# A change to a kernel

A Trainium2 kernel in Tile. Each change is traced through the code before it is run; then its result is given, and at the end why.

## The inputs

From the reference program:

~~~python
D_MODEL = 2048
BATCH = 1
SEQ = 512
DEPTH = 1
CTX_LEN = 256
GRID_W = 64
HEAD_DIM = 128
ATT_W = (3 * D_MODEL) // 4
N_Q_HEADS = ATT_W // HEAD_DIM
N_KV_HEADS = 4
Q_PER_KV = N_Q_HEADS // N_KV_HEADS
KV_W = N_KV_HEADS * HEAD_DIM
FNET_W = D_MODEL // 4
N_FNET_GROUPS = 4
FNET_GROUP = FNET_W // N_FNET_GROUPS
ROPE_THETA = 10000.0
ROPE_AXIS_DIM = HEAD_DIM // 2
ROPE_NFREQ = ROPE_AXIS_DIM // 2
Q_BLOCK = 128
EPS = 1e-6
OFF_Q = 0
OFF_K = OFF_Q + ATT_W
OFF_V = OFF_K + KV_W
OFF_ZA = OFF_V + KV_W
OFF_UB = OFF_ZA + ATT_W
OFF_ZB = OFF_UB + FNET_W
OFF_GA = OFF_ZB + FNET_W
OFF_GB = OFF_GA + D_MODEL
IN_W = OFF_GB + D_MODEL
R_ZA = 0
R_UB = OFF_UB - OFF_ZA
R_ZB = OFF_ZB - OFF_ZA
R_GA = OFF_GA - OFF_ZA
R_GB = OFF_GB - OFF_ZA
kernel_name = "hybrid_gqa_fnet_gated_dit_block"
_drawn_inputs = setup_inputs
def setup_inputs(seed: int = 0) -> dict:
    key = jax.random.key(seed)
    ks = jax.random.split(key, 16)
    f32 = jnp.float32
    nrm = lambda k, shape, s: jax.random.normal(k, shape, f32) * s
    return {
        "x": nrm(ks[0], (BATCH, SEQ, D_MODEL), 1.0),
        "c": nrm(ks[1], (BATCH, D_MODEL), 1.0),
        "ctx": nrm(ks[2], (BATCH, CTX_LEN, D_MODEL), 1.0),
        "c_ctx": nrm(ks[3], (D_MODEL,), 1.0),
        "w_ada": nrm(ks[4], (DEPTH, D_MODEL, 3 * D_MODEL), D_MODEL ** -0.5),
        "b_ada": nrm(ks[5], (DEPTH, 3 * D_MODEL), 0.01),
        "norm_g": 1.0 + nrm(ks[6], (DEPTH, D_MODEL), 0.01),
        "w_in": nrm(ks[7], (DEPTH, D_MODEL, IN_W), D_MODEL ** -0.5),
        "q_norm_g": 1.0 + nrm(ks[8], (DEPTH, HEAD_DIM), 0.01),
        "k_norm_g": 1.0 + nrm(ks[9], (DEPTH, HEAD_DIM), 0.01),
        "w_proj_a": nrm(ks[10], (DEPTH, ATT_W, D_MODEL), ATT_W ** -0.5),
        "w_proj_b": nrm(ks[11], (DEPTH, FNET_W, D_MODEL), FNET_W ** -0.5),
        "w_out": nrm(ks[12], (DEPTH, D_MODEL, D_MODEL), D_MODEL ** -0.5),
        "final_g": 1.0 + nrm(ks[13], (D_MODEL,), 0.01),
    }
def setup_inputs(seed=0):
    import zlib
    import numpy as np
    out = dict(_drawn_inputs(seed))
    spreads = {}
    factors = {'ctx': 5.043,
     'b_ada': 8.0,
     'norm_g': 8.0,
     'q_norm_g': 8.0,
     'k_norm_g': 8.0,
     'final_g': 5.567}
    for name, (base, spread) in spreads.items():
        noise = np.random.default_rng([zlib.crc32(name.encode()), seed]).standard_normal(out[name].shape)
        drawn = base * np.exp(spread * noise) if base else spread * noise
        out[name] = __import__('jax').numpy.asarray(drawn.astype(out[name].dtype))
    for name, factor in factors.items():
        out[name] = (out[name] * factor).astype(out[name].dtype)
    return out
~~~

## The kernel

This version passes the check below. Parts that the changes do not touch are left out, as marked.

~~~python
from contextlib import ExitStack
import numpy as np
import concourse.bass as bass
import concourse.tile as tile
from concourse import mybir
from concourse._compat import with_exitstack
from concourse.masks import make_identity
F32 = mybir.dt.float32
F32R = mybir.dt.float32r
ACT = mybir.ActivationFunctionType
ALU = mybir.AluOpType
AX = mybir.AxisListType
PSUM = bass.MemoryType.PSUM
DRAM = bass.MemoryType.DRAM
P = 128
D = 2048
T = 512
C = 256
KK = D // P
HD = 128
NH = 12
NKV = 4
GQ = NH // NKV
NKEY = T + C
KT = NKEY // P
EPS = 1e-6
GRID = 64
THETA = 10000.0
O_Q, O_K, O_V, O_ZA, O_UB, O_ZB, O_GA, O_GB, IN_W = 0, 1536, 2048, 2560, 4096, 4608, 5120, 7168, 9216
START = [O_UB + P * i for i in range(4)] + [O_ZB + P * i for i in range(4)] + [O_Q, O_Q + P]
NS = len(START)
GROUPS = [(0, 1), (1, 1), (2, 2), (4, 4), (8, 4), (12, 4)]
RAW = 4
HL, MORE_HL = 3, 2
FORMS = ("Z5", "S2", "S3", "S4")
CHAIN = ((0, 0), (0, 1), (1, 1), (1, 0))
PRODUCTS = (("P1", "A11", 0, "a"), ("Q5", "Z5", 1, "b"), ("P2", "A12", ((1, 0),), "a"), ("Q6", "S2", 2, "b"),
            ("P7", "S3", ((0, 1), (1, 1)), "c"), ("Q3", "S4", ((1, 1),), "b"), ("Q4", "A22", 3, "c"))
ONE_GROUP = ("P1", "Q5", "P2", "Q6", "P7", "Q3", "Q4")
OUT_GROUP = ("P1", "P2", "Q5", "Q6", "P7", "Q3", "Q4")
BY_DVE_GATES, BY_DVE_OUT = (1,), ()
CHUNKS = (0, 2, 1, 3)
BRANCH_A, BRANCH_B = (0, 1, 2, 3, 4, 5), (6, 7)
def between(g, name, pc):
    f = {"P1": "Z5", "P2": "S2", "Q6": "S3", "P7": "S4"}.get(name)
    return [(f, pc - 1)] if f and g == 0 and pc in (1, 2) else []
XCH = [(0, 2), (2, 2), (4, 4), (8, 4), (12, 2), (14, 2)]
def start_pieces():
    off, r = 0, []
    for kb, nk in GROUPS:
        per = 8 // nk
        new = [(kb, nk, t, min(per, NS - t)) for t in range(0, NS, per)]
        new += [(kb + i, min(2, nk), -1, 4) for i in range(0, nk, 2)]
        for p in new:
            cols = p[1] * p[3] * P
            r.append((off, cols) + p)
            off += cols * P
    return r
@with_exitstack
def block_kernel(ctx, tc, xT, ctxT, x, c_row, w_ss, w_gate, vecs, qkg, rope, dft_c, dft_s,
                 w_start, w_kv, w_m, w_g, w_pab, w_o, final_g, out):
    nc = tc.nc
    sb = lambda name, bufs=1, side="left": ctx.enter_context(tc.tile_pool(name=name, bufs=bufs, side=side))
    def region(name, side="left", **kw):
        st = ExitStack()
        return st, st.enter_context(tc.tile_pool(name=name, bufs=1, side=side, **kw))
    const = sb("const")
    hm = sb("hm", KK)
    wp = sb("wp")
    bst, bpool = region("bpool", "right")
    q01 = bpool.tile([P, 2, T], F32, name="q01")
    rc = bpool.tile([P, C], F32, name="rc")
    dsc = ctx.enter_context(tc.tile_pool(name="dsc", bufs=1, space=DRAM))
    gs = dsc.tile([KK, P], F32, name="gs")
    yb_d = dsc.tile([2, 4, P, 2, 512], F32, name="yb_d")
    b_d = dsc.tile([2, P, 2, T], F32, name="b_d")
    at_d = dsc.tile([NH // 2, P, 2, T], F32, name="at_d")
    f_d = dsc.tile([4, P, 8, 256], F32, name="f_d")
    g_d = dsc.tile([2, 2, 4, P, 1024], F32, name="g_d")
    pss, ps = region("ps", None, space=PSUM)
    cnt = [0]
    def uid(s):
        cnt[0] += 1
        return f"{s}{cnt[0]}"
    turns = {}
    def slot(pool, shape, dt=F32):
        n = turns[pool] = turns.get(pool, -1) + 1
        return pool.tile([P] + list(shape), dt, tag=f"s{n % KK}", bufs=1, name=uid("s"))
    def hm_tile(shape, dt, name):
        return slot(hm, shape[1:], dt)
    def bank(shape=(P, 512)):
        return ps.tile(list(shape), F32, tag="b1", bufs=4, name=uid("pb"))
    def bank2():
        return ps.tile([P, 1024], F32, tag="b2", bufs=2, name=uid("pd"))
    def split_from(src, hi, lo):
        nc.scalar.activation(hi, src, ACT.Copy)
        nc.vector.tensor_tensor(lo, src, hi.bitcast(F32), op=ALU.subtract)
    todo, ahead = [], []
    chain, left = [], [0] * 4
    raw_pools, hl_pools = [(wp, RAW, "raw", RAW)], [wp] * HL
    class Piece:
        def __init__(self, key, parts, cols, n, kind="wp", stage=None, pc=0, nxt=None, dst=None):
            self.key, self.parts, self.cols, self.n, self.kind = key, parts, cols, n, kind
            self.stage, self.pc, self.nxt, self.dst = stage, pc, nxt, dst
            self.raws, self.out, self.aside = [], None, False
    def stream(key, src, *a, **k):
        todo.append(Piece(key, src if isinstance(src, list) else [src], *a, **k))
    def start_load():
        e = todo[0]
        used = [p for a in ahead for p, _ in a.raws]
        free = [p for p in raw_pools for _ in range(p[1] - used.count(p))]
        if len(e.parts) > len(free) or e.stage == 0 and (not chain or left[e.pc]):
            return False
        todo.pop(0)
        for p, src in zip(free, e.parts):
            raw = p[0].tile([P, 1024], F32, tag=p[2], bufs=p[3], name=uid("wr"))[:, : e.cols]
            nc.sync.dma_start(raw, src)
            e.raws.append((p, raw))
        if e.stage == 0:
            nc.sync.dma_start(chain[e.pc], e.first)
            left[e.pc] = 1
        ahead.append(e)
        return True
    def load_more():
        while todo and len(ahead) < 8 and start_load():
            pass
    class Halves:
        def __init__(self, parts):
            self.parts = parts
        def __getitem__(self, i):
            return self.parts[i[1]]
    def hl_tiles():
        hl_pools.append(hl_pools.pop(0))
        pool = hl_pools[-1]
        if isinstance(pool, tuple):
            return [slot_tile(p, (1024,), F32R) for p in pool]
        if isinstance(pool, int):
            return [Halves([pairs[2 * pool + k][i][:, :, 256:] for k in range(2)]) for i in range(2)]
        return [pool.tile([P, 1024], F32R, tag=t, bufs=hl_pools.count(pool), name=uid("w" + t)) for t in ("hi", "lo")]
    def split_piece(e):
        if e.out is not None or e.kind == "raw":
            return
        raws = [r for _, r in e.raws]
        src = raws.pop(0) if e.stage is None else chain[e.pc]
        for r in raws:
            nc.vector.tensor_tensor(src, src, r, op=ALU.add)
        hi, lo = e.dst() if e.dst else hl_tiles()
        if isinstance(hi, Halves):
            for k in range(2):
                split_from(src[:, 512 * k : 512 * k + 512].rearrange("p (a c) -> p a c", a=2), hi.parts[k], lo.parts[k])
        else:
            hi, lo = hi[:, : e.cols], lo[:, : e.cols]
            split_from(src, hi, lo)
        if e.nxt is not None:
            nc.gpsimd.dma_start(src, e.nxt, accum_op=ALU.add)
        if e.stage == 3:
            left[e.pc] = 0
        r = lambda t: t if isinstance(t, Halves) else t.rearrange("p (n m) -> p n m", n=e.n)
        e.out = (r(hi), r(lo))
    def get(key):
        load_more()
        turn = [e for e in ahead if not e.aside]
        assert turn[0].key == key, (turn[0].key, key)
        for e in turn[: len(hl_pools)]:
            split_piece(e)
        load_more()
        e = turn[0]
        ahead.remove(e)
        free.extend(p[0::2] for p, _ in e.raws if p in retired)
        return e.raws[0][1] if e.kind == "raw" else e.out
    def get_aside(key):
        while not any(e.key == key for e in ahead):
            assert start_load(), key
        e = next(e for e in ahead if e.key == key)
        ahead.remove(e)
        return e.raws[0][1]
    free, retired, home = [], [], {}
    def slot_tile(p, shape, dt):
        return p[0].tile([P] + list(shape), dt, tag=p[1], bufs=1, name=uid("s"))
    def take(shape, dt=F32, pool=None):
        p = next((p for p in free if p[0] is pool), free[0])
        free.remove(p)
        t = slot_tile(p, shape, dt)
        home[id(t)] = p, t
        return t
    def give(*ts):
        free.extend(home.pop(id(t))[0] for t in ts)
    def mm3(o, ah, al, bh, bl, start, stop, cont=False):
        nc.tensor.matmul(o, ah, bh, start=start, stop=False, skip_group_check=cont)
        nc.tensor.matmul(o, ah, bl, start=False, stop=False, skip_group_check=cont)
        nc.tensor.matmul(o, al, bh, start=False, stop=stop, skip_group_check=cont)
    ident = const.tile([P, P], F32, name="ident")
    make_identity(nc, ident)
    ones = const.tile([P, P], F32, name="ones")
    nc.vector.memset(ones, 1.0)
    mhalf = const.tile([P, 16], F32, name="mhalf")
    nc.vector.memset(mhalf, -0.5)
    eps_t = const.tile([P, 1], F32, name="eps_t")
    nc.vector.memset(eps_t, EPS)
    small = const.tile([P, 6 * KK], F32, name="small")
    nc.sync.dma_start(small, vecs)
    cvt, bada, ng = small[:, : 2 * KK], small[:, 2 * KK : 5 * KK], small[:, 5 * KK :]
    bsc1 = const.tile([P, KK], F32, name="bsc1")
    nc.vector.tensor_scalar(bsc1, bada[:, KK : 2 * KK], 1.0, None, op0=ALU.add)
    shift = const.tile([P, KK, 2], F32, name="shift")
    gain = const.tile([P, KK, 2], F32, name="gain")
    gcol = const.tile([P, KK], F32, name="gcol")
    gparts = const.tile([P, 2 * KK], F32, name="gparts")
    pairs = []
    hhi = [None] * KK
    hlo = [None] * KK
    for p in start_pieces():
        stream(("start", p), w_start[p[0] : p[0] + P * p[1]].rearrange("(p c) -> p c", p=P), p[1], p[2 + 1])
# ... lines 214 to 219 left out
    def stream_m(i):
        for h in range(2):
            stream(("m", i, h), w_m[i, h], 1024, 8)
    stream_m(10)
    fills = []
    for h in range(NH):
        if h + 2 < NH:
            fills.append(h)
        if h + 1 < NH:
            fills.append(11 + h)
    for i in fills:
        stream_m(i)
    s_tiles = []
    def tiles():
        s_tiles.extend(take((1024,), F32R, fm) for _ in range(2))
        return s_tiles[-2:]
    def stream_product(name, g, w, by_dve):
        what = next(p[2] for p in PRODUCTS if p[0] == name)
        for pc in range(4):
            key = (name, g, pc)
            if isinstance(what, tuple):
                stream(key, [w[a, b, pc] for a, b in what], 1024, 2)
            else:
                part = lambda i: w[CHAIN[i][0], CHAIN[i][1], pc]
                stream(key, [part(what)] if what in by_dve else [], 1024, 2, stage=what, pc=pc,
                       nxt=part(what + 1) if what < 3 and what + 1 not in by_dve else None)
                todo[-1].first = part(0)
    flat = lambda v: v.rearrange("p t c -> p (t c)")
    DONE = {"P2": (0, 0), "P7": (1, 1), "Q3": (0, 1), "Q4": (1, 0)}
# ... lines 249 to 253 left out
    for g in range(4):
        for name in ONE_GROUP:
            stream_product(name, g, w_g[g], BY_DVE_GATES)
            if g >= 2 and name in DONE:
                half, c = DONE[name]
                stream(("yb", half, 2 * (g % 2) + c), flat(yb_d[half, 2 * (g % 2) + c]), 1024, 2, "raw")
    S = {}
    for n, j in enumerate(CHUNKS):
        for pc in BRANCH_A:
            if n == 0:
                stream(("src", pc), flat(at_d[pc]), 1024, 2, dst=tiles)
            stream(("pab", j, pc), w_pab[j, pc], 1024, 2)
    for name in OUT_GROUP:
        stream_product(name, 4, w_o[1], BY_DVE_OUT)
        if name in DONE:
            half, c = DONE[name]
            stream(("x", half, 2 + c), flat(x[half, 2 + c]), 1024, 1, "raw")
    for name in ONE_GROUP:
        stream_product(name, 5, w_o[0], BY_DVE_OUT)
        half, c = {"P2": (0, 0), "P7": (1, 1), "Q3": (1, 0)}.get(name, (0, 0))
        if name == "Q3":
            stream(("x", 0, 1), flat(x[0, 1]), 1024, 1, "raw")
            todo.insert(len(todo) - 5, todo.pop())
        if name in ("P2", "P7", "Q3"):
            stream(("x", half, c), flat(x[half, c]), 1024, 1, "raw")
    bbst, bbpool = region("bb", "right")
    bb = bbpool.tile([P, 4, T], F32, name="bb")
    pst, ppool = region("part", "right")
    part = ppool.tile([P, NS - 2, T], F32, name="part")
    vals = ppool.tile([P, 4, T], F32, name="vals")
    pt = lambda i: part[:, i, :] if i < NS - 2 else q01[:, i - NS + 2, :]
    pa, pap = region("pa", "right")
    xt = pap.tile([P, KK, T], F32, name="xt")
    def wada_load(kb, h):
        w = pap.tile([P, 8, 256], F32, tag="wada", bufs=4, name=uid("wa"))
        (nc.gpsimd if kb > 1 else nc.sync).dma_start(w, w_ss[kb, :, 8 * h : 8 * h + 8, :])
        return w
    for a, n in XCH:
        nc.sync.dma_start(xt[:, a : a + n, :], xT[:, a : a + n, :])
    c2 = pap.tile([P, KK, 32], F32, name="c2")
    nc.vector.memset(c2, 0.0)
    rt = pap.tile([P, 1], F32, name="rt")
    ce = pap.tile([P, 2 * KK], F32, name="ce")
    nc.scalar.activation(ce, cvt, ACT.Exp, scale=-1.0)
    nc.scalar.activation(rt, ce[:, 0:1], ACT.Sqrt)
    nc.vector.tensor_scalar(ce, ce, 1.0, None, op0=ALU.add)
    nc.vector.reciprocal(ce, ce)
    nc.vector.tensor_tensor(c2[:, :, 0:2].rearrange("p k j -> p j k"),
                            cvt.rearrange("p (j k) -> p j k", j=2),
                            ce.rearrange("p (j k) -> p j k", j=2), op=ALU.mult)
    def squares(srcs, n, r, new, run=None):
        acc = bank2()
        for q in range(0, KK, 2):
            a, b = new(), new()
            for t, src in zip((a, b), srcs(q)):
                if run is None and t is b and q in (4, 8, 10):
                    nc.vector.tensor_tensor(t, src, src, op=ALU.mult)
                else:
                    nc.scalar.activation(t, src, ACT.Square)
            nc.vector.tensor_tensor(a, a, b, op=ALU.add)
            if run is None:
                nc.tensor.matmul(acc[:, :n], ones, a, start=q == 0, stop=q == KK - 2)
            elif q == 0:
                nc.vector.tensor_copy(run, a)
            else:
                nc.vector.tensor_tensor(run, run, a, op=ALU.add)
        if run is not None:
            nc.tensor.matmul(acc[:, :n], ones, run, start=True, stop=True)
        nc.scalar.activation(r, acc[:, :n], ACT.Sqrt, bias=eps_t[:, 0:1], scale=1.0 / D)
        nc.vector.reciprocal(r, r)
    wada = {(0, h): wada_load(0, h) for h in range(2)}
    while todo and len(ahead) < 3:
        start_load()
    wada.update({(1, h): wada_load(1, h) for h in range(2)})
    def make_h(hi, lo, src, rr, kb, j, pool, n):
        tmp = pool.tile([P, n], F32, tag="htmp", bufs=2, name=uid("ht"))
        nc.vector.scalar_tensor_tensor(tmp, src, gain[:, kb, j : j + 1], rr, op0=ALU.mult, op1=ALU.mult)
        nc.scalar.activation(hi, tmp, ACT.Identity, bias=shift[:, kb, j : j + 1])
        nc.vector.scalar_tensor_tensor(lo, tmp, shift[:, kb, j : j + 1], hi.bitcast(F32),
                                       op0=ALU.add, op1=ALU.subtract)
    def matvec(acc, pieces):
        kk = 0
        for w in pieces:
            for k in range(w.shape[1]):
                j = kk % 4
                nc.tensor.matmul(acc[32 * j : 32 * j + 32, :256], c2[:, kk, :], w[:, k, :],
                                 start=kk < 4, stop=kk >= KK - 4)
                kk += 1
    def columns(acc, kb):
        o = pap.tile([P, 256], F32, tag="ada_o", bufs=2, name=uid("ado"))
        nc.scalar.copy(o, acc[:, :256])
        sp = acc[:, 512:768]
        for i in range(2):
            nc.tensor.transpose(sp[:, P * i : P * i + P], o[:, P * i : P * i + P], ident)
        if kb == 0:
            warm(5, o)
        r = pap.tile([P, 2, 2], F32, tag="ada_r", bufs=2, name=uid("adr"))
        nc.vector.tensor_reduce(r, sp.rearrange("p (h g r) -> p h r g", h=2, g=4)[:, :, 0:2, :], axis=AX.X, op=ALU.add)
        return r
    def warm(n, src):
        for _ in range(n):
            nc.tensor.matmul(wacc[:, :256], ones, src, start=True, stop=True)
    def start_work():
        ends = {kb + nk for kb, nk in GROUPS}
        begins = {kb for kb, nk in GROUPS}
        def keep(dst, acc, first):
            if first:
                nc.scalar.copy(dst, acc)
            else:
                nc.vector.tensor_tensor(dst, acc, dst, op=ALU.add)
        vacc = None
        for p in start_pieces():
            kb, nk, t, nt = p[2:]
            wh, wl = get(("start", p))
            if t >= 0:
                for i in range(nt):
                    acc = bank()
                    c = slice(P * i, P * i + P)
                    for k in range(nk):
                        mm3(acc, wh[:, k, c], wl[:, k, c], hhi[kb + k], hlo[kb + k], k == 0, k == nk - 1)
                    keep(pt(t + i), acc, kb == 0)
                    yield 3 * nk
            else:
                if kb in begins:
                    vacc = [bank() for _ in range(4)]
                for i in range(4):
                    c = slice(P * i, P * i + P)
                    for k in range(nk):
                        mm3(vacc[i], hhi[kb + k][:, c], hlo[kb + k][:, c], wh[:, k, :], wl[:, k, :],
                            kb in begins and k == 0, kb + nk in ends and k == nk - 1)
                    if kb + nk in ends:
                        keep(vals[:, i, :], vacc[i], kb == 0)
                    yield 3 * nk
    def modulation(kb):
        acc = bank2()
        matvec(acc, pieces := [wada.pop((kb, h), None) or wada_load(kb, h) for h in range(2)])
        if kb == 0:
            warm(3, pieces[1][:, 7, :])
        sp = columns(acc, kb)
        nc.vector.tensor_scalar(shift[:, kb, :], sp[:, 0, :], bada[:, kb : kb + 1], None, op0=ALU.add)
        nc.vector.tensor_scalar(gain[:, kb, :], sp[:, 1, :], bsc1[:, kb : kb + 1], ng[:, kb : kb + 1],
                                op0=ALU.add, op1=ALU.mult)
    wacc = bank()
    rx = pap.tile([P, T], F32, name="rx")
    squares(lambda q: (xt[:, q, :], xt[:, q + 1, :]), T, rx, lambda: hm_tile([P, 2, T], F32, name=uid("sq"))[:, 0, :])
    modulation(0)
    work = start_work()
    done = 0
    for kb in range(KK):
        if kb:
            modulation(kb)
        if kb % 2 == 0:
            pairs.append([hm_tile([P, 2, T], F32R, name=uid(n)) for n in ("hh", "hl")])
        hhi[kb], hlo[kb] = (t[:, kb % 2, :] for t in pairs[-1])
        make_h(hhi[kb], hlo[kb], xt[:, kb, :], rx, kb, 0, pap, T)
        full = max([k + n for k, n in GROUPS if k + n <= kb] or [0])
        owed = 42 * full
        lim = min(owed, done + 48)
        while done < lim:
            done += next(work)
    pa.close()
    for _ in work:
        pass
    hX, lX = (lambda k: hhi[k]), (lambda k: hlo[k])
    def silu_into(dst, z, tmp_pool):
        e = tmp_pool.tile([P, T], F32, tag="sil", bufs=1, name=uid("e"))
        nc.scalar.activation(e, z, ACT.Tanh, scale=0.5)
        nc.vector.scalar_tensor_tensor(dst, e, 1.0, z, op0=ALU.add, op1=ALU.mult)
    def mtile(i, acc):
        for h in range(2):
            wh, wl = get(("m", i, h))
            for k in range(8):
                kk = 8 * h + k
                mm3(acc, wh[:, k, :], wl[:, k, :], hhi[kk], hlo[kk], kk == 0, kk == KK - 1)
                yield
    fn, fnp = region("fn")
    uh = fnp.tile([P, 4, T], F32R, name="uh")
    ul = fnp.tile([P, 4, T], F32R, name="ul")
    fch = fnp.tile([P, 2, 256], F32R, name="fch")
    fsq = fnp.tile([P, 2, 2, 2, T], F32R, name="fsq")
    def halves(g):
        u2 = fnp.tile([P, T], F32, tag="u2", bufs=2, name=uid("u2"))
        nc.vector.tensor_tensor(u2[:, :256], part[:, g, :256], part[:, g, 256:], op=ALU.add)
        nc.vector.tensor_tensor(u2[:, 256:], part[:, g, :256], part[:, g, 256:], op=ALU.subtract)
        split_from(u2, uh[:, g, :], ul[:, g, :])
    halves(0)
    for q in range(2):
        split_from(get(("dfts", q)).rearrange("p (m n) -> p m n", m=2), fsq[:, 0, q], fsq[:, 1, q])
    raw = get(("dftc", 0))
    split_from(raw, fch[:, 0, :], fch[:, 1, :])
    for g in range(1, 4):
        halves(g)
    AH = {}
    def channels(g):
        ah = fnp.tile([P, 4, 256], F32R, tag="ah", bufs=2, name=uid("ah"))
        al = fnp.tile([P, 4, 256], F32R, tag="al", bufs=2, name=uid("al"))
        for m2 in range(2):
            acc = bank()
            for i in range(2):
                mt = 2 * m2 + i
                s = slice(mt * P, (mt + 1) * P)
                mm3(acc[:, 256 * i : 256 * i + 256], uh[:, g, s], ul[:, g, s], fch[:, 0, :], fch[:, 1, :], True, True)
            split_from(acc.rearrange("p (i n) -> p i n", i=2), ah[:, 2 * m2 : 2 * m2 + 2, :], al[:, 2 * m2 : 2 * m2 + 2, :])
        AH[g] = ah, al
    def positions(g):
        ah, al = AH.pop(g)
        acc = bank()
        for e in range(2):
            o = acc[:, 256 * e : 256 * e + 256]
            n = slice(256 * e, 256 * e + 256)
            for a in range(2):
                c = slice(128 * a, 128 * a + 128)
                for r in range(2):
                    mm3(o, ah[:, 2 * e + r, c], al[:, 2 * e + r, c], fsq[:, 0, a, r, n], fsq[:, 1, a, r, n],
                        a == 0 and r == 0, a == 1 and r == 1)
        alt = lambda v: v.rearrange("p (s e) -> p e s", e=2)
        nc.vector.scalar_tensor_tensor(alt(bb[:, g, :]), acc.rearrange("p (e s) -> p e s", e=2), 1.0 / 256.0,
                                       alt(part[:, 4 + g, :]), op0=ALU.mult, op1=ALU.mult)
    crs, crp = region("cr", "right")
    def ct_load(q):
        ct = crp.tile([P, 2, C], F32, tag="ct", bufs=2, name=uid("ct"))
        nc.sync.dma_start(ct, ctxT[:, q : q + 2, :])
        return ct[:, 0, :], ct[:, 1, :]
    def gate_b(g):
        z = part[:, 4 + g, :]
        e = fnp.tile([P, T], F32, tag="sil", bufs=2, name=uid("e"))
        nc.scalar.activation(e, z, ACT.Sigmoid)
        nc.vector.tensor_tensor(z, z, e, op=ALU.mult)
# ... lines 482 to 488 left out
    squares(ct_load, C, rc, lambda: crp.tile([P, C], F32, tag="sq", bufs=4, name=uid("sq")),
            crp.tile([P, C], F32, name="run"))
    crs.close()
    fn.close()
    for i in range(2):
        nc.gpsimd.dma_start(b_d[i], bb[:, 2 * i : 2 * i + 2, :])
    kvs, kvp = region("kvp")
    kvh = kvp.tile([P, NKV, 2, NKEY], F32R, name="kvh")
    kvl = kvp.tile([P, NKV, 2, NKEY], F32R, name="kvl")
    for t in range(4):
        s = slice(t * P, (t + 1) * P)
        split_from(vals[:, t, :].rearrange("p (h d) -> p h d", h=4), kvh[:, :, 1, s], kvl[:, :, 1, s])
    pst.close()
    bbst.close()
    cp, cpp = region("cp", "right")
    hch = cpp.tile([P, KK, C], F32R, name="hch")
    hcl = cpp.tile([P, KK, C], F32R, name="hcl")
    kr, krp = region("kr")
    ropek = krp.tile([P, 2, 4, HD], F32, name="ropek")
    gt = krp.tile([P, 2, HD], F32, name="gt")
# ... lines 509 to 512 left out
    def context_rows(kb):
        ct = cpp.tile([P, 2, C], F32, tag="ct", bufs=2, name=uid("ct"))
        nc.sync.dma_start(ct, ctxT[:, kb : kb + 2, :])
        for i in range(2):
            make_h(hch[:, kb + i, :], hcl[:, kb + i, :], ct[:, i, :], rc, kb + i, 1, cpp, C)
    def head_rstd(src, pool):
        sq = pool.tile([P, 4, HD], F32, tag="sq", bufs=1, name=uid("sq"))
        nc.scalar.activation(sq, src, ACT.Square)
        ss = pool.tile([P, 4], F32, tag="ss", bufs=2, name=uid("ss"))
        nc.vector.tensor_reduce(ss, sq, axis=AX.X, op=ALU.add)
        nc.gpsimd.tensor_scalar(ss, ss, 1.0 / HD, EPS, op0=ALU.mult, op1=ALU.add)
        nc.gpsimd.tensor_tensor(ss, ss, mhalf[:, 0:4], op=ALU.pow)
        return ss
    def key_rows(acc, t):
        rr = head_rstd(acc, krp)
        kn = krp.tile([P, 4, HD], F32, tag="kn", bufs=1, name=uid("kn"))
        if t < 4:
            cosb = ropek[:, 0, t, None, :].broadcast_to([P, 4, HD])
            nc.vector.tensor_tensor(kn, acc, cosb, op=ALU.mult)
            t2 = krp.tile([P, 4, HD], F32, tag="sq", bufs=1, name=uid("t2"))
            r5 = lambda v: v.rearrange("p h (a f j) -> p h a f j", a=2, f=2)
            for f in range(2):
                sinb = ropek[:, 1, t, None, :].broadcast_to([P, 4, HD])
                nc.vector.tensor_tensor(r5(t2)[:, :, :, f, :], r5(acc)[:, :, :, 1 - f, :],
                                        r5(sinb)[:, :, :, f, :], op=ALU.mult)
            nc.vector.tensor_tensor(kn, kn, t2, op=ALU.add)
        else:
            nc.vector.tensor_tensor(kn, acc, gt[:, None, 0, :].broadcast_to([P, 4, HD]), op=ALU.mult)
        nc.vector.tensor_tensor(kn, kn, rr[:, :, None].broadcast_to([P, 4, HD]), op=ALU.mult)
        return kn
    def key_turn(kn, t):
        s = slice(t * P, (t + 1) * P)
        tp = bank()
        for h in range(4):
            nc.tensor.transpose(tp[:, h * P : (h + 1) * P], kn[:, h, :], ident)
        split_from(tp.rearrange("p (h d) -> p h d", h=4), kvh[:, :, 0, s], kvl[:, :, 0, s])
    keys, kn = [], None
    for which, half in ((0, 0), (0, 1), (1, 1)):
        toks = range(3 * half, 3 * half + 3) if which == 0 else (4, 5)
        b = bank2()
        accs = [b[:, :512], b[:, 512:], bank()]
        for pc in range(8):
            wh, wl = get(("kv", which, half, pc))
            if half == 0:
                context_rows(2 * pc)
            for k in range(2):
                kk = 2 * pc + k
                for a, t in zip(accs, toks):
                    s = slice(t * P, (t + 1) * P) if t < 4 else slice((t - 4) * P, (t - 3) * P)
                    xh, xl = (hhi[kk][:, s], hlo[kk][:, s]) if t < 4 else (hch[:, kk, s], hcl[:, kk, s])
                    mm3(a, xh, xl, wh[:, k, :], wl[:, k, :], kk == 0, kk == KK - 1)
            if keys and pc in (1, 3, 5):
                a, t = keys.pop(0)
                key_turn(kn, t)
                if keys:
                    kn = key_rows(*keys[0])
        for a, t in zip(accs, toks):
            a = a.rearrange("p (h d) -> p h d", h=4)
            s = slice(t * P, (t + 1) * P)
            if which == 1:
                split_from(a, kvh[:, :, 1, s], kvl[:, :, 1, s])
            else:
                keys.append((a, t))
        if keys:
            kn = key_rows(*keys[0])
# ... lines 578 to 580 left out
    ropeq = atp.tile([P, 2, 4, HD], F32, name="ropeq")
    gq = atp.tile([P, 2, HD], F32, tag="sq", bufs=1, name="gq")
# ... lines 583 to 587 left out
    def silu_of_row(half):
        row = atp.tile([P, 1024], F32, tag="crow", bufs=1, name=uid("crow"))
        nc.scalar.dma_start(row, c_row[:, 1024 * half : 1024 * half + 1024].broadcast_to([P, 1024]))
        for i in range(2):
            r = row[:, T * i : T * i + T]
            e = atp.tile([P, T], F32, tag="hs", bufs=2, name=uid("cs"))
            nc.scalar.activation(e, r, ACT.Tanh, scale=0.5)
            nc.vector.scalar_tensor_tensor(r, e, 1.0, r, op0=ALU.add, op1=ALU.mult)
        return row
    def gate_piece(q, row, w):
        nc.vector.scalar_tensor_tensor(w, w, 0.5, row, op0=ALU.mult, op1=ALU.mult, accum_out=gparts[:, q : q + 1])
# ... lines 599 to 601 left out
    def q_first(h, qe):
        tp = bank()
        for t in range(4):
            nc.tensor.transpose(tp[:, t * P : (t + 1) * P], qe[:, t * P : (t + 1) * P], ident)
        v = tp.rearrange("p (t d) -> p t d", t=4)
        rr = head_rstd(v, atp)
        qn = atp.tile([P, 4, HD], F32, tag="qn", bufs=1, name=uid("qn"))
        nc.vector.tensor_tensor(qn, v, ropeq[:, 0], op=ALU.mult)
        t2 = atp.tile([P, 4, HD], F32, tag="sq", bufs=1, name=uid("t2"))
        r4 = lambda w: w.rearrange("p t (a f j) -> p (t a) f j", a=2, f=2)
        nc.vector.tensor_tensor(r4(t2), r4(v)[:, :, ::-1, :], r4(ropeq[:, 1]), op=ALU.mult)
        nc.vector.tensor_tensor(qn, qn, t2, op=ALU.add)
        nc.vector.tensor_tensor(qn, qn, rr[:, :, None].broadcast_to([P, 4, HD]), op=ALU.mult)
        later.append([14, lambda: q_second(h, qn)])
    def q_second(h, qn):
        tq = bank()
        for t in range(4):
            nc.tensor.transpose(tq[:, t * P : (t + 1) * P], qn[:, t, :], ident)
        qh = atp.tile([P, T], F32R, tag="qh", bufs=2, name=uid("qh"))
        ql = atp.tile([P, T], F32R, tag="ql", bufs=2, name=uid("ql"))
        split_from(tq, qh, ql)
        qs[h] = qh, ql
    def q_done(h, acc):
        qe = atp.tile([P, T], F32, tag="qn", bufs=1, name=uid("qe"))
        nc.scalar.copy(qe, acc)
        later.append([4, lambda: q_first(h, qe)])
    def z_done(h, acc):
        z = atp.tile([P, T], F32, tag="z", bufs=2, name=uid("z"))
        silu_into(z, acc, atp)
        zs[h] = z
    def pair(tag):
        return ps2.tile([P, 2, 512], F32, tag=tag, bufs=2, name=uid(tag))
    forms = {"A11": [(hhi[j][:, :256], hlo[j][:, :256]) for j in range(8)],
             "A12": [(hhi[j + 8][:, :256], hlo[j + 8][:, :256]) for j in range(8)],
             "A22": [(hhi[j + 8][:, 256:], hlo[j + 8][:, 256:]) for j in range(8)]}
    jobs = []
    def job():
        if jobs:
            jobs.pop(0)()
    class Banks:
        def __init__(self):
            self.b = [pair("y") for _ in range(2)]
        def __getitem__(self, i):
            return self.b[i[1]][i[0], 0, i[2]]
    class Group:
        def __init__(self, g, forms, new, done, tags, last=None):
            self.g, self.forms, self.new, self.done, self.tags, self.last = g, forms, new, done, tags, last
            self.acc, self.V = {}, None
        def mm(self, a, form, j, t, w, start, stop, cont=False):
            s = slice(t * P, (t + 1) * P)
            ah, al = self.forms[form][j]
            mm3(a[:, t, :], ah[:, s], al[:, s], w[0][:, j % 2, :], w[1][:, j % 2, :],
                start, stop, cont)
        def run(self, name):
            form, which = next((f, c) for n, f, _, c in PRODUCTS if n == name)
            start = which not in self.acc
            if start:
                self.acc[which] = Banks() if self.last and which == "c" else pair(self.tags[which])
            a = self.acc[which]
            if name == "Q4" and self.last:
                return self.finish(a, form)
            for pc in range(4):
                w = get((name, self.g, pc))
                for k in range(2):
                    for t in range(2):
                        self.mm(a, form, 2 * pc + k, t, w, start and pc == 0 and k == 0,
                                pc == 3 and k == 1, cont=not start)
                for f, h in between(self.g, name, pc):
                    self.forms[f][4 * h : 4 * h + 4] = split_form(whole.pop((f, h)), fm)
                job()
            sub = lambda o, x, y: nc.vector.tensor_tensor(o, x, y, op=ALU.subtract)
            if name == "P1":
                self.X = self.new()
                nc.scalar.copy(self.X, a)
            elif name == "Q5":
                self.Y = self.new()
                nc.scalar.copy(self.Y, a)
            elif name == "P2":
                self.done(0, 0, a, None)
            elif name == "Q6":
                self.V = self.new()
                sub(self.V, a, self.X)
                sub(self.Y, self.V, self.Y)
            elif name == "P7" and self.last:
                for t in range(2):
                    sub(self.V[:, t, :], self.V[:, t, :], a[:, t, :])
                self.done(1, 1, self.V, self.V)
            elif name == "P7":
                sub(self.V, self.V, a)
                self.done(1, 1, self.V, self.V)
            elif name == "Q3":
                if not self.last:
                    sub(self.X, a, self.X)
                self.done(0, 1, a if self.last else self.X, self.X)
            elif name == "Q4":
                sub(self.Y, a, self.Y)
                self.done(1, 0, self.Y, self.Y)
        def finish(self, a, form):
            w = []
            for t in range(2):
                for j in range(8):
                    if len(w) <= j // 2:
                        w.append(get(("Q4", self.g, j // 2)))
                        job()
                        job()
                    self.mm(a, form, j, t, w[j // 2], False, j == 7, cont=True)
                self.last(self.Y, a, t)
    def gate_done(half, c, v, t):
        t = new_ev() if t is None else t
        g = group.g
        nc.scalar.activation(t, v, ACT.Sigmoid)
        if g >= 2:
            yb = get(("yb", half, 2 * (g % 2) + c))
            nc.vector.tensor_tensor(flat(t), flat(t), yb, op=ALU.mult)
        nc.scalar.dma_start(g_d[g // 2, half, 2 * (g % 2) + c], t.rearrange("p t c -> p (t c)"))
    def filler():
        for i in fills:
            acc = bank()
            yield from mtile(i, acc)
            if i < 10:
                q_done(i + 2, acc)
            else:
                z_done(i - 10, acc)
        bsl = []
        for i in range(2):
            raw = get(("b", i)).rearrange("p (n a c) -> p n a c", n=2, a=2)
            for n in range(2):
                hi, lo = (v[:, :, 256:] for v in pairs[2 * i + n])
                split_from(raw[:, n], hi, lo)
                bsl.append((hi, lo))
        for j in CHUNKS:
            w = [get(("pab", j, pc)) for pc in BRANCH_B]
            for t in range(4):
                if t % 2 == 0:
                    y = new_yb()
                acc = bank()
                a, s = t // 2, slice((t % 2) * P, (t % 2) * P + P)
                for k in range(4):
                    hi, lo = bsl[k]
                    mm3(acc, hi[:, a, s], lo[:, a, s], w[k // 2][0][:, k % 2, :], w[k // 2][1][:, k % 2, :], k == 0, k == 3)
                    if k < 3:
                        yield
                nc.scalar.copy(y[:, t % 2, :], acc)
                if t % 2 == 1:
                    nc.scalar.dma_start(yb_d[a, j], y)
                yield
    new_yb = lambda: atp.tile([P, 2, T], F32, tag="y2", bufs=1, name=uid("yb"))
    fl = filler()
    def fill(n):
        for _ in range(n):
            next(fl, None)
            for e in later:
                e[0] -= 1
            while later and later[0][0] <= 0:
                later.pop(0)[1]()
    q_first(0, q01[:, 0, :])
    acc = bank()
    for n, _ in enumerate(mtile(10, acc)):
        pass
# ... lines 761 to 766 left out
    def form_row(j):
        hs = []
        for kb in (j, j + 8):
            t = atp.tile([P, T], F32, tag="hs", bufs=2, name=uid("hs"))
            nc.vector.tensor_tensor(t, hhi[kb].bitcast(F32), hlo[kb].bitcast(F32), op=ALU.add)
            hs.append(t)
        a11, a21, a12, a22 = hs[0][:, :256], hs[0][:, 256:], hs[1][:, :256], hs[1][:, 256:]
        f = atp.tile([P, 4, 256], F32, tag="f4", bufs=1, name=uid("f4"))
        nc.vector.tensor_tensor(f[:, 0, :], a21, a22, op=ALU.subtract)
        nc.vector.tensor_tensor(f[:, 2, :], a11, a21, op=ALU.subtract)
        nc.vector.tensor_tensor(f[:, 1, :], f[:, 2, :], a22, op=ALU.add)
        nc.vector.tensor_tensor(f[:, 3, :], a12, f[:, 1, :], op=ALU.subtract)
        nc.gpsimd.dma_start(f_d[:, :, j, :].rearrange("f p c -> p f c"), f)
    ats, probs, pts = {}, {}, {}
    NSTEP = 4 * NH
    def scores(i):
        h, t = divmod(i, 4)
        g = h // GQ
        qh, ql = qs[h]
        s = slice(t * P, (t + 1) * P)
        sc = bank2()
        for a, b in ((0, 512), (512, 768)):
            mm3(sc[:, a:b], qh[:, s], ql[:, s], kvh[:, g, 0, a:b], kvl[:, g, 0, a:b], True, True)
        mx = atp.tile([P, 4], F32, tag="mx", bufs=2, name=uid("mx"))
        nc.vector.tensor_reduce(mx[:, 0:1], sc[:, :NKEY], axis=AX.X, op=ALU.max, negate=True)
        p = atp.tile([P, NKEY], F32, tag="p", bufs=2, name=uid("p"))
# ... lines 793 to 796 left out
    def turn(i):
        p = probs.pop(i)
        tp = bank2()
        for k in range(KT):
            nc.tensor.transpose(tp[:, k * P : (k + 1) * P], p[:, k * P : (k + 1) * P], ident)
        if i % 2 == 0:
            pts[i // 2] = (atp.tile([P, KT, 256], F32R, tag="pth", bufs=1, name=uid("pth")),
                           atp.tile([P, KT, 256], F32R, tag="ptl", bufs=1, name=uid("ptl")))
        a, b = pts[i // 2]
        c = slice((i % 2) * P, (i % 2) * P + P)
        split_from(tp[:, :NKEY].rearrange("p (k q) -> p k q", k=KT), a[:, :, c], b[:, :, c])
    def values(half):
# ... lines 809 to 815 left out
        if half % 2 == 0:
            ats[h] = atp.tile([P, T], F32, tag="at", bufs=2, name=uid("at"))
# ... lines 818 to 847 left out
    rp = ctx.enter_context(tc.tile_pool(name="rp", bufs=1, reuse_waits="tile"))
    chain += [rp.tile([P, 1024], F32, name=f"R{pc}") for pc in range(4)]
    raw_pools.append((rp, 2, "raw", 2))
    fm = ctx.enter_context(tc.tile_pool(name="fm", bufs=1, reuse_waits="tile"))
    evs, evp = region("evp", "right", reuse_waits="tile")
    raw_pools.append((evp, 2, "raw", 2))
    new_ev = lambda: evp.tile([P, 2, 512], F32, tag="ev", bufs=4, name=uid("ev"))
    new_yb = new_ev
    rows4 = lambda hi, lo: [(hi[:, j, :], lo[:, j, :]) for j in range(4)]
    def split_form(src, pool):
        hi, lo = slot(pool, (4, 256), F32R), slot(pool, (4, 256), F32R)
        split_from(src, hi, lo)
        return rows4(hi, lo)
# ... lines 861 to 866 left out
    def load_form(i):
        for h in range(2):
            if (i, h) == (3, 1):
                whole[FORMS[i], h] = new_ev().rearrange("p t (j c) -> p (t j) c", j=2)
            nc.gpsimd.dma_start(whole[FORMS[i], h], f_d[i, :, 4 * h : 4 * h + 4, :])
# ... lines 872 to 874 left out
    ps2 = ctx.enter_context(tc.tile_pool(name="ps2", bufs=1, space=PSUM, reuse_waits="tile"))
# ... lines 876 to 889 left out
    gp = ctx.enter_context(tc.tile_pool(name="gp", bufs=1, side="right", reuse_waits="tile"))
    free += [(p, f"s{i}") for p, n in ((gp, 6), (hm, KK)) for i in range(n)]
    def load_gate(which, half, j):
        t = take((2, 512), pool=gp)
        nc.gpsimd.dma_start(t, g_d[which, half, j].rearrange("p (t c) -> p t c", t=2))
        return t
    raws, merged, mf, comb = {}, {}, {n: [None] * 8 for n in ("A11", "A12", "A22") + FORMS}, {}
    held = {}
    def turn_merged(j, i, tag):
        tp = pair(tag)
        for b in range(2):
            for t in range(4):
                c = slice((2 * i + b) * P, (2 * i + b + 1) * P)
                nc.tensor.transpose(tp[:, b, t * P : (t + 1) * P], merged[j, t // 2][:, t % 2, c], ident)
        if i == 0:
            raws[j] = [take((4, 256)) for _ in range(2)]
        else:
            give(merged[j, 0], merged[j, 1])
        for h in range(2):
            nc.scalar.copy(raws[j][h][:, 2 * i : 2 * i + 2, :], tp[:, :, 256 * h : 256 * h + 256])
# ... lines 910 to 924 left out
        src = {"A11": a11, "S3": a11, "S2": a11, "Z5": a21, "A12": a12, "S4": a12, "A22": a22}[name]
        hi, lo = take((4, 256), F32R), take((4, 256), F32R)
        split_from(src, hi, lo)
        mf[name][4 * h : 4 * h + 4] = rows4(hi, lo)
        held[name, h] = hi, lo
        give(*dead)
    def form_job(name, h):
        return lambda: form(name, h)
# ... lines 933 to 973 left out
    def load_rows(g):
        for l, src in ((gates, gs.rearrange("(o k) p -> o (k p)", o=1)), (fgs, final_g)):
            l[g] = take((2, 512))
            nc.scalar.dma_start(l[g], src[:, 1024 * g : 1024 * g + 1024].broadcast_to([P, 1024]))
    row = lambda l, j: l[j // 2][:, j % 2, None, :].broadcast_to([P, 2, 512])
    ssq = const.tile([P, 4, 5], F32, name="ssq")
# ... lines 980 to 982 left out
    def squares_of(v, t, i):
        nc.scalar.activation(squared[:, : v.shape[-1]], v, ACT.Square, accum_out=ssq[:, t, i : i + 1])
    def finish_chunk(half, j):
        t = o[half, j]
        for i in range(2):
            squares_of(t[:, i, :], 2 * half + i, j)
        nc.vector.tensor_tensor(t, t, row(fgs, j), op=ALU.mult)
    def prepare(t, half, j):
        o[half, j] = t
        nc.vector.tensor_tensor(t, t, row(gates, j), op=ALU.mult)
        nc.vector.tensor_tensor(t, get_x(half, j), t, op=ALU.subtract)
# ... lines 994 to 1008 left out
    def get_x(half, j):
        return get(("x", half, j)).rearrange("p (t c) -> p t c", t=2)
    def rms(t):
        r = const.tile([P, 2], F32, tag="r", bufs=4, name=uid("r"))
        nc.vector.tensor_reduce(r[:, 0:1], ssq[:, t, :], axis=AX.X, op=ALU.add)
        nc.scalar.activation(r[:, 1:2], r[:, 0:1], ACT.Sqrt, bias=eps_t[:, 0:1], scale=1.0 / D)
        nc.vector.reciprocal(r[:, 1:2], r[:, 1:2])
        return r[:, 1:2]
    def store(t, j, q=None):
        (q or nc.sync).dma_start(out[t * P : (t + 1) * P, 512 * j : 512 * j + 512], o[t // 2, j][:, t % 2, :])
    def scale_early(t):
        r = rms(t)
        for j in (2, 3, 0, 1):
            v = o[0, j][:, t, :]
            if j == 1:
                nc.vector.scalar_tensor_tensor(v, v, r, fgs[0][:, 1, :], op0=ALU.mult, op1=ALU.mult)
            elif j == 2:
                nc.vector.tensor_scalar(v, v, r, None, op0=ALU.mult)
            else:
                nc.scalar.mul(v, v, r)
            store(t, j)
# ... lines 1030 to 1049 left out
    def free_form(name):
        for h in range(2):
            give(*held.pop((name, h)))
# ... lines 1053 to 1065 left out
        free_form(next(f for n, f, _, _ in PRODUCTS if n == name))
# ... lines 1067 to 1086 left out
def _layout(x, c, ctx, c_ctx, w_ada, b_ada, norm_g, w_in, q_norm_g, k_norm_g, w_proj_a, w_proj_b, w_out, final_g):
    A = lambda v: np.ascontiguousarray(v)
# ... lines 1089 to 1117 left out
    def chunks(w):
        w = w.reshape(8, 2, P, -1, 512).transpose(3, 0, 2, 1, 4)
        return w.reshape(w.shape[0], 8, P, 1024)
# ... lines 1121 to 1127 left out
def kernel(**inputs):
    import concourse.bacc as bacc
    from concourse.bass_utils import run_bass_kernel_spmd
    arrays = _layout(**inputs)
    nc = bacc.Bacc("TRN2", target_bir_lowering=False, num_devices=1, dynamic_dma_scratch_size=4096)
    aps = {k: nc.dram_tensor(f"in_{k}", v.shape, mybir.dt.from_np(v.dtype), kind="ExternalInput").ap()
           for k, v in arrays.items()}
    out = nc.dram_tensor("out_y", (T, D), F32, kind="ExternalOutput").ap()
    with tile.TileContext(nc) as tc:
        block_kernel(tc, **aps, out=out)
    r = run_bass_kernel_spmd(nc, [{f"in_{k}": v for k, v in arrays.items()}], core_ids=[0])
    return r.results[0]["out_y"].reshape(1, T, D)
~~~

## The check

Each version is built for the chip and then run in the instruction-level simulator with its race detector on. The run must end, and the outputs must be finite and agree with the reference within bounds. A version can fail by a data race, a semaphore race, a deadlock, NaN or inf, wrong values, a read of memory that it has not written, or a refusal by the build. The simulator fills memory that was never written with NaN and refuses most reads of bytes that still belong to an earlier tile. Tile gives a tile its slot at its first write; tiles of one tag take their slots in the order in which the code first writes them, while other ready work may be reordered; a deadlock over slots is found when the kernel is built. The race detector takes semaphore waits and drains, with what follows from them, as order. Queue order serves between TensorE's matmuls and transposes, except in the row-tile case below; on another engine it does not order a compute instruction's write after an earlier compute instruction's read, whatever the distance. It also counts as data races, when nothing orders them, two engines on one PSUM bank and 32-partition quadrant, reads included; two matmuls from different row tiles of one tiling mode into one bank and quadrant; and two Pool instructions in which different Q7 cores both read or both write the same 16 partitions, the cores being counted from each operand's start partition. A wait on an engine's compute instruction covers its earlier compute instructions. Most reads of SBUF or PSUM bytes last written under another tensor's name are refused, padding included.

## Change 1, to the kernel above

~~~diff
--- before.py
+++ after.py
@@ -50,6 +50,8 @@
     for kb, nk in GROUPS:
         per = 8 // nk
         new = [(kb, nk, t, min(per, NS - t)) for t in range(0, NS, per)]
+        if kb == 0:
+            new = [(0, 1, 0, 2)] + [(0, 1, t, 4) for t in range(2, NS, 4)]
         new += [(kb + i, min(2, nk), -1, 4) for i in range(0, nk, 2)]
         for p in new:
             cols = p[1] * p[3] * P
@@ -301,26 +303,46 @@
     nc.vector.tensor_tensor(c2[:, :, 0:2].rearrange("p k j -> p j k"),
                             cvt.rearrange("p (j k) -> p j k", j=2),
                             ce.rearrange("p (j k) -> p j k", j=2), op=ALU.mult)
-    def squares(srcs, n, r, new, run=None):
+    def squares(srcs, n, r, new, run):
         acc = bank2()
         for q in range(0, KK, 2):
             a, b = new(), new()
             for t, src in zip((a, b), srcs(q)):
-                if run is None and t is b and q in (4, 8, 10):
-                    nc.vector.tensor_tensor(t, src, src, op=ALU.mult)
-                else:
-                    nc.scalar.activation(t, src, ACT.Square)
+                nc.scalar.activation(t, src, ACT.Square)
             nc.vector.tensor_tensor(a, a, b, op=ALU.add)
-            if run is None:
-                nc.tensor.matmul(acc[:, :n], ones, a, start=q == 0, stop=q == KK - 2)
-            elif q == 0:
+            if q == 0:
                 nc.vector.tensor_copy(run, a)
             else:
                 nc.vector.tensor_tensor(run, run, a, op=ALU.add)
-        if run is not None:
-            nc.tensor.matmul(acc[:, :n], ones, run, start=True, stop=True)
+        nc.tensor.matmul(acc[:, :n], ones, run, start=True, stop=True)
         nc.scalar.activation(r, acc[:, :n], ACT.Sqrt, bias=eps_t[:, 0:1], scale=1.0 / D)
         nc.vector.reciprocal(r, r)
+    def token_norms():
+        t = hm_tile([P, 2, T], F32, name=uid("nm"))
+        pick, r = t[:, 0, :].rearrange("p (t c) -> p t c", t=4), t[:, 1, :P]
+        nc.gpsimd.memset(pick, 0.0)
+        for t in range(4):
+            nc.gpsimd.memset(pick[32 * t : 32 * t + 1, t, :], 1.0)
+        acc = bank2()[:, :T]
+        for q in range(0, KK, 2):
+            a, b = (hm_tile([P, 2, T], F32, name=uid("sq"))[:, 0, :] for _ in range(2))
+            nc.scalar.activation(a, xt[:, q, :], ACT.Square)
+            if q in (4, 8, 10):
+                nc.vector.tensor_tensor(b, xt[:, q + 1, :], xt[:, q + 1, :], op=ALU.mult)
+            else:
+                nc.scalar.activation(b, xt[:, q + 1, :], ACT.Square)
+            nc.vector.tensor_tensor(a, a, b, op=ALU.add)
+            nc.tensor.matmul(acc, ones, a, start=q == 0, stop=q == KK - 2)
+        for t in range(4):
+            k = slice(32 * t, 32 * t + 32)
+            nc.scalar.activation(r[k], acc[k, t * P : t * P + P], ACT.Sqrt, bias=eps_t[k, 0:1], scale=1.0 / D)
+        nc.vector.reciprocal(r, r)
+        return pick, r
+    def spread(pick, r):
+        acc = bank()
+        for t in range(4):
+            nc.tensor.matmul(acc[:, t * P : t * P + P], pick[:, t, :], r, start=True, stop=True)
+        return acc
     wada = {(0, h): wada_load(0, h) for h in range(2)}
     while todo and len(ahead) < 3:
         start_load()
@@ -346,7 +368,7 @@
         for i in range(2):
             nc.tensor.transpose(sp[:, P * i : P * i + P], o[:, P * i : P * i + P], ident)
         if kb == 0:
-            warm(5, o)
+            warm(4, o)
         r = pap.tile([P, 2, 2], F32, tag="ada_r", bufs=2, name=uid("adr"))
         nc.vector.tensor_reduce(r, sp.rearrange("p (h g r) -> p h r g", h=2, g=4)[:, :, 0:2, :], axis=AX.X, op=ALU.add)
         return r
@@ -388,14 +410,15 @@
         acc = bank2()
         matvec(acc, pieces := [wada.pop((kb, h), None) or wada_load(kb, h) for h in range(2)])
         if kb == 0:
-            warm(3, pieces[1][:, 7, :])
+            rx0.append(spread(*norms))
         sp = columns(acc, kb)
         nc.vector.tensor_scalar(shift[:, kb, :], sp[:, 0, :], bada[:, kb : kb + 1], None, op0=ALU.add)
         nc.vector.tensor_scalar(gain[:, kb, :], sp[:, 1, :], bsc1[:, kb : kb + 1], ng[:, kb : kb + 1],
                                 op0=ALU.add, op1=ALU.mult)
     wacc = bank()
     rx = pap.tile([P, T], F32, name="rx")
-    squares(lambda q: (xt[:, q, :], xt[:, q + 1, :]), T, rx, lambda: hm_tile([P, 2, T], F32, name=uid("sq"))[:, 0, :])
+    rx0 = []
+    norms = token_norms()
     modulation(0)
     work = start_work()
     done = 0
@@ -405,7 +428,9 @@
         if kb % 2 == 0:
             pairs.append([hm_tile([P, 2, T], F32R, name=uid(n)) for n in ("hh", "hl")])
         hhi[kb], hlo[kb] = (t[:, kb % 2, :] for t in pairs[-1])
-        make_h(hhi[kb], hlo[kb], xt[:, kb, :], rx, kb, 0, pap, T)
+        make_h(hhi[kb], hlo[kb], xt[:, kb, :], rx if kb else rx0[0], kb, 0, pap, T)
+        if kb == 0:
+            nc.scalar.copy(rx, rx0[0])
         full = max([k + n for k, n in GROUPS if k + n <= kb] or [0])
         owed = 42 * full
         lim = min(owed, done + 48)
~~~

### Trace

1. The diff, in order.
 - `start_pieces`: for `kb == 0` the column pieces become `(0,1,0,2)`, then `t` from 2 in fours. This touches offsets into `w_start`, `wp` raw tiles and `get` keys.
 - `squares`: `run` becomes mandatory and the per-q matmul path goes. The caller that remains passes `crp` tiles.
 - `token_norms`: a new `hm` tile holding `pick` and `r`, Pool memsets, sixteen `hm` tiles named `sq`, one `b2` PSUM tile, four ScalarE activations on 32 partitions each, and a reciprocal.
 - `spread`: a `b1` bank and four matmuls.
 - `columns`: `warm(5, o)` becomes `warm(4, o)`.
 - `modulation`: `warm(3, ...)` becomes `rx0.append(spread(*norms))`.
 - Top level: `norms = token_norms()` replaces the `squares` call. `make_h` at kb 0 reads a PSUM bank, then `nc.scalar.copy(rx, rx0[0])`.

2. Pieces. NS = 10 and the first group is (0, 1). Before: per = 8, giving t = 0 with 8 tiles and t = 8 with 2. Now: (t 0, 2 tiles), (t 2, 4), (t 6, 4). Tiles 0 to 9 are each covered once. Widths are 256, 512 and 512 columns, all at most the 1024 of a raw tile; 1280 columns in all, as before. `start_work` and the streaming loop both iterate the same function. Whether `_layout` packs by the same function is in left-out lines; the printed readers agree among themselves. Does `keep(pt(t + i), acc, kb == 0)` still address the right tile? With t = 6, i = 3 it is `pt(9)`, the second half of `q01`. Closed.

3. `squares` for the context. The printed call gives `run` as a `crp` tile; q = 0 copies `a` into it, later trips add, and one matmul with start and stop True follows. That is the branch it already took with `run` given, so nothing changes there.

4. Values in `token_norms` and `spread`. `ones` times the squares puts each token's sum on every partition of `acc`. For t = 2, partitions 64 to 95 take columns 256 to 383 into `r[64:96]`, so `r[64, n]` is the norm of token 256 + n. `pick[:, 2, :]` is 1 on partition 64 and 0 elsewhere, so the matmul gives `r[64, n]` on all output partitions, columns 256 to 383. All 128 partitions of `r` are written before the reciprocal, and `memset(pick, 0.0)` covers 128 by 512, so no NaN enters the contraction. The name `t` is rebound to an integer only after both views are taken. Arithmetic is right.

5. Operand legality. `scalar_tensor_tensor(tmp, src, gain, rr)` now has `rr` in PSUM and `src` in SBUF. The Trainium skill's PSUM page allows one PSUM tensor input per VectorE instruction, so this is legal. The activations start at partitions 0, 32, 64 and 96 in input, bias and output alike. Pool touches only SBUF.

6. Pool memsets. Does `memset(pick[32 * t : 32 * t + 1, t, :], 1.0)` race with the full memset? For t = 1 the core counted from start partition 32 is core 0, while the full memset writes partition 32 with core 2. The GPSIMD page says consecutive Pool instructions are no barrier between cores and a semaphore wait is needed. The bytes overlap under one tile, so a write-after-write dependence is tracked, and Tile generates the semaphores. The printed lines do not show whether that wait is emitted; this leaves a small doubt.

7. PSUM. `token_norms` uses one of two `b2` buffers and `modulation(0)` the other; kb 1 waits for one of them to be released, the first by the four activations. In `b1`, `rx0` and `wacc` are both dead after kb 0, before `vacc` asks for four. DVE and ACT both read the `rx0` bank, in `make_h` and in the copy; Tile serializes same-bank pairs of two engines within a tensor. No cycle here.

8. The `hm` slots. `hm_tile` calls `slot(hm, ...)`, which runs `n = turns[pool] = turns.get(pool, -1) + 1` and gives `tag=f"s{n % KK}", bufs=1`. KK = 16, so there are 16 tags of one buffer each. The old `squares` took 8 × 2 = 16 tiles, exactly one round. How many does `token_norms` take? Let the `nm` tile be number n0.
 - q = 0: a is n0 + 1, b is n0 + 2.
 - q = 6: a is n0 + 7, b is n0 + 8.
 - q = 14: a is n0 + 15, b is n0 + 16.
 The total is 17. The tag of n0 + 16 is the tag of n0, whatever n0 is. With n0 = 0 the last `b` wants `s0`, the slot of `pick` and `r`.

9. Can `nm` be released by then? Its first write is `nc.gpsimd.memset(pick, 0.0)`, ahead of `b` in code order, so it holds the slot first. A release depends on all accessors of the tile. These include `nc.scalar.activation(r[k], acc[k, ...])`, the reciprocal and the four matmuls in `spread`, all later than the q loop.

10. What do those accessors need? The activations read `acc`, which is complete only after the q = 14 matmul with `stop=q == KK - 2`. That matmul reads `a` after `tensor_tensor(a, a, b)`, which needs `b`. The first write of that `b` is `nc.scalar.activation(b, xt[:, q + 1, :], ACT.Square)`, as 14 is not in (4, 8, 10), and it needs the slot of `nm`. So `b` waits for the release of `nm`, which waits for `spread`, then `r`, then `acc`, then `b`. The cycle is closed.

11. Could reordering avoid it? Tiles of one tag are first written in code order, so `b` cannot take the slot before `nm`. With `bufs=1` there is no second buffer; the pool's own `bufs` of KK is overridden by the argument in `slot`. The cycle stands on every schedule.

12. Ranking. The slot cycle of steps 8 to 11 is certain and is found while the kernel is built, before any run. The Pool memset doubt of step 6 is only possible and would come later. The forecast is a deadlock over an `hm` slot, the seventeenth tile taking the tag of the first while the first is still needed.

Verdict before the run: it deadlocks (chance of passing: 3 in 100).

### Result

The version deadlocked.

~~~text
DeadlockException: Deadlock detected!
Tile s43_193 (needed by I-195, InstActivation from kernel.py::333) is waiting for a slot of tag 's0' of pool 'hm' (bufs=1); all of that tag's slots are held by s10_143.
Tile whi67_299 (needed by I-301, InstActivation from kernel.py::98) is waiting for a slot of tag 'hi' of pool 'wp' (bufs=3); all of that tag's slots are held by whi58_275, whi60_279, whi62_283.
Tile wr97_410 (needed by I-411, InstDMACopy from kernel.py::119) is waiting for a slot of tag 'raw' of pool 'wp' (bufs=4); all of that tag's slots are held by wr57_273, wr66_297, wr73_323, wr80_349.
If the tiles on a line above must be live at the same time, raise bufs= for their tag or give some of them another tag.
  line 1161, in kernel: with tile.TileContext(nc) as tc:
~~~

## Trying a fix

Steps 8 to 11 found this fault: `s43_193` is the seventeenth tile, the last `b`; `s10_143` is the tile of `pick` and `r` in `s0`. The `wp` lines for `hi` and `raw` follow downstream. A repair must take sixteen `hm` tiles, keeping later tags as before.

~~~diff
--- before.py
+++ after.py
@@ -326,5 +326,7 @@
         acc = bank2()[:, :T]
         for q in range(0, KK, 2):
-            a, b = (hm_tile([P, 2, T], F32, name=uid("sq"))[:, 0, :] for _ in range(2))
+            sq = hm_tile([P, 2, T], F32, name=uid("sq"))
+            a = sq[:, 0, :]
+            b = sq[:, 1, :] if q == KK - 2 else hm_tile([P, 2, T], F32, name=uid("sq"))[:, 0, :]
             nc.scalar.activation(a, xt[:, q, :], ACT.Square)
             if q in (4, 8, 10):
~~~

The last pair of squares shares one tile in disjoint halves, so the loop takes 15 tiles and `pick` with `r` one: tags `s0` to `s15`, each once. The first `hh` tile then takes `s0`, whose last readers, the `spread` matmuls, need nothing from it. No space is added. What remains is the doubt of step 6 about the Pool memsets, whose cores differ on partitions 32, 64 and 96, and left-out lines around `w_start`. Chance of passing: 72 in 100.

The patched version passed the check.

The run confirms that the slot cycle is gone and that the kept Pool memsets pass; the patched version was not run on a chip. The patch cures the fault and keeps the whole change, giving up only separate slots for the last pair of squares. "A repair must take sixteen `hm` tiles" is too strong: at most sixteen removes this cycle, and exactly sixteen only keeps the later tags. A tile from `pap` for `pick` and `r` is another place, if space allows.

## Why change 1 failed

The deciding rule is the tag arithmetic in `slot`: sixteen tags of one buffer each go round, so a tile that stays live while sixteen more are taken meets its own tag. Before the change, `squares` also made one full round, but held no `hm` tile across its trips, so every slot could be released in turn.

On a chip. The build stops while the instructions are being ordered, so no program exists and nothing reaches a chip.

The trace in hindsight. Steps 8 to 11 decided it.

Step 7 holds on the printed lines: `work` first advances at kb 1 of the main loop, so the three column pieces with their ten `bank()` calls, and then `vacc`, all come after the last printed uses of `rx0` and `wacc`; the message names no PSUM tag.

Step 6 left open whether a wait separates the Pool memsets. The patched version keeps those lines and passed, which settles the doubt for the check. Step 2 rested on left-out `_layout`; the pass shows the pieces agree.

To carry over. When a change adds a long-lived tile to a rotation of single-buffer tags, count that tile itself and the tiles taken between its first write and its last read; if the count passes the number of tags, the rotation comes back to that tile's own tag. It is a deadlock when a use that the tile's release waits for depends, as here, on the tile that asks for the slot; otherwise the later tile only waits.
